# A change to a kernel

A Trainium2 kernel in raw Bass. Each change is traced through the code before it is run; then its result is given, and at the end why.

## The inputs

From the reference program:

~~~python
D_MODEL = 1024
BATCH = 1
SEQ = 256
DEPTH = 2
HEAD_DIM = 64
N_HEADS_A = 8
N_HEADS_B = 8
D_A = N_HEADS_A * HEAD_DIM
D_B = N_HEADS_B * HEAD_DIM
D_MIX = D_A + D_B
D_IN = 4 * D_A + 4 * D_B
SPLIT_POINTS = (D_A, 2 * D_A, 3 * D_A, 4 * D_A,
                4 * D_A + D_B, 4 * D_A + 2 * D_B, 4 * D_A + 3 * D_B)
DILATED_PATTERNS = ((128, 1), (512, 4), (2048, 16))
MOBA_BLOCK = 256
MOBA_TOPK = 3
MOBA_QCHUNK = 128
ROPE_THETA = 500000.0
ROPE_DIM = HEAD_DIM // 4
RMS_EPS = 1e-6
NEG_INF = -1e30
GRID_W = 64
CTX_LEN = 256
N_SUB = 3
D_FF = 2816
NA_HEADS = 8
NA_HEAD_DIM = 64
NA_KH = 8
NA_KW = 16
ML_HEADS = 4
ML_HEAD_DIM = 128
ML_CHUNK = 128
ROPE_THETA_2 = 10000.0
SG_CHUNK = 128
SG_WIDTH = 2048
SG_GROUPS = 8
NA_WIDTH = NA_HEADS * NA_HEAD_DIM
ML_WIDTH = ML_HEADS * ML_HEAD_DIM
MIX_WIDTH = NA_WIDTH + ML_WIDTH
N_GATES = 4 * ML_HEADS
P_EVEN = 3 * NA_WIDTH + 4 * ML_WIDTH + N_GATES
N_EVEN = (DEPTH + 1) // 2
N_ODD = DEPTH // 2
EPS = 1e-6
def setup_inputs(seed=0):
    out = dict(first_inputs(seed))
    for name, value in second_inputs(seed + 1).items():
        if name != "x":
            out[name + "_2"] = value
    return out
def setup_inputs(seed=0):
    import zlib
    import numpy as np
    out = dict(_drawn_inputs(seed))
    spreads = {}
    factors = {'pre_norm_gain': 3.022,
     'post_norm_gain': 3.651,
     'b_ada': 2.821,
     'b_mod_2': 2.726,
     'norm_g_2': 2.909,
     'na_rpb_2': 25.931,
     'ml_head_g_2': 22.818,
     'sg_ln_g_2': 8.0,
     'sg_ln_b_2': 41.68,
     'sg_b_s_2': 3.138}
    for name, (base, spread) in spreads.items():
        noise = np.random.default_rng([zlib.crc32(name.encode()), seed]).standard_normal(out[name].shape)
        drawn = base * np.exp(spread * noise) if base else spread * noise
        out[name] = jnp.asarray(drawn.astype(out[name].dtype))
    for name, factor in factors.items():
        out[name] = (out[name] * factor).astype(out[name].dtype)
    return out
~~~

## The kernel

This version passes the check below. Parts that the changes do not touch are left out, as marked.

~~~python
import itertools
from contextlib import ExitStack
import numpy as np
import concourse.bass as bass
from concourse import mybir
F32 = mybir.dt.float32
F32R = mybir.dt.float32r
I32 = mybir.dt.int32
ALU = mybir.AluOpType
ACT = mybir.ActivationFunctionType
AXX = mybir.AxisListType.X
D = 1024
# ... lines 13 to 17 left out
    out, at = {}, 0
# ... lines 19 to 24 left out
def shape_constants():
    c = np.zeros((128, NCONST), np.float32)
    def put(name, a):
        o, n = CO[name]
        c[:a.shape[0], o:o + n] = a.reshape(a.shape[0], n)
# ... lines 30 to 54 left out
    f = np.where(d >= 0, 0.0, NEG).astype(np.float32)
    r = np.where(d <= 0, 0.0, NEG).astype(np.float32)
    mlm = np.concatenate([f[:128], f[128:], r[:128], r[128:]], axis=1)
# ... lines 58 to 64 stand in the diff
        for k in range(k0, k1, 2):
            out.append((name, ix, k * 128, (n0,)))
    def ffn(l, f, halves):
# ... lines 68 to 81 left out
        for kind, g in (("k", 1), ("v", 1), ("g", 0), ("g", 1)):
# ... lines 83 to 87 left out
    for kind in PROJ2:
# ... lines 89 to 100 left out
W_B1, W_F00, W_MX, W_F01, W_F10, W_SG, W_F11, W_ALL = (0, 40), 80, 146, 182, 248, 314, 362, 428
STAGES = ("a0", "a1", "m00", "m01", "m02", "m10", "m11", "m12")
TARGETS = [s + k for s in STAGES for k in ("sh", "sc", "gt")] + ["x00sh", "x00sc", "x00gt", "x01sh", "x01sc"]
TG = {name: i for i, name in enumerate(TARGETS)}
# ... lines 105 to 117 left out
    at = {}
# ... lines 119 to 128 left out
VT = vector_times()
NHI, NHX, CTX_FROM, CTX_TO = 6, 2, 72, W_F01
NSLOT, NARENA, NCTX, NXC = 9, 7, 2, 2
# ... lines 132 to 138 stand in the diff
        before.append(max(held.get(b, -1), before[-1] if before else -1))
        held[b] = n
    return where, before
# ... lines 142 to 169 left out
def place_stream():
    kinds = ["base"] * NSLOT + ["arena"] * NARENA + ["ctx"] * NCTX + ["xc"] * NXC
    where, before, free, holder = {}, {}, [-2.0] * len(kinds), {}
# ... lines 173 to 178 left out
        free[s], holder[s] = r, item
# ... lines 180 to 184 left out
        self.name, self.sem, self.n, self.at, self.known = name, None, 0, {}, False
    def put(self, *what, by=1):
        self.n += by
        assert not self.known or self.at[what] == self.n, (self.name, what)
        assert self.known or what not in self.at, (self.name, what)
        self.at[what] = self.n
        return by
# ... lines 192 to 199 left out
class Engine:
    def __init__(self, e):
        self.e, self.seen = e, {}
    def wait_ge(self, signal, value):
        if value > self.seen.get(signal.name, 0):
            self.seen[signal.name] = value
            self.e.wait_ge(signal.sem, value)
    def mm(self, out, a, b, start, stop):
        return self.e.matmul(out, a, b, start=start, stop=stop)
    def tr(self, out, a, ident):
        return self.e.transpose(out, a, ident)
    def act(self, out, a, f, **kw):
        return self.e.activation(out, a, f, **kw)
    def tt(self, out, a, b, op):
        return self.e.tensor_tensor(out, a, b, op)
    def ts(self, out, a, s1, s2, op0, op1=None, **kw):
        if op1 is None:
            return self.e.tensor_scalar(out, a, s1, None, op0, **kw)
        return self.e.tensor_scalar(out, a, s1, s2, op0, op1, **kw)
    def stt(self, out, a, s, b, op0, op1):
        return self.e.scalar_tensor_tensor(out=out, in0=a, scalar=s, in1=b, op0=op0, op1=op1)
    def ttr(self, out, a, b, scale, op0, op1, accum, init):
        return self.e.tensor_tensor_reduce(out=out, in0=a, in1=b, scale=scale, scalar=init, op0=op0, op1=op1,
                                           accum_out=accum)
    def scan(self, out, a, b, init, op0, op1):
        return self.e.tensor_tensor_scan(out, a, b, init, op0, op1)
    def cp(self, out, a):
        return self.e.tensor_copy(out, a)
    def recip(self, out, a):
        return self.e.reciprocal(out, a)
    def sum(self, out, a):
        return self.e.reduce_sum(out, a, axis=AXX)
    def memset(self, out, v):
        return self.e.memset(out, v)
    def dma(self, out, a):
        return self.e.dma_start(out, a)
class Bank:
    def __init__(self, ap):
        self.ap, self.till = ap, ()
    def free(self):
        return [(s, s.of(*what)) for s, *what in self.till]
class Ring:
    def __init__(self, of):
        self.of, self.i = of, 0
    def take(self):
        b = self.of[self.i % len(self.of)]
        self.i += 1
        return b
def build(nc, I, out):
    ctx = ExitStack()
    with ctx:
        SB0, SB1 = 16512, 229312
        ctx.enter_context(nc.sbuf_tensor("sb_all", [128, (SB1 - SB0) // 4], F32))
        place = [SB0]
        def sb(name, shape, dt=F32, at=None):
            n = (4 * int(np.prod(shape[1:])) + 31) // 32 * 32
            if at is None:
                at = place[0]
                place[0] += n
            assert at + n <= SB1, (name, at + n - SB1)
            return nc.alloc_sbuf_tensor_at("sb_" + name, shape, dt, offset=at)
        signals = []
        def signal(name):
            s = Signal(name)
            s.sem = ctx.enter_context(nc.semaphore(name))
# ... lines 265 to 271 stand in the diff
            ring.append(sb(f"w{n}", [128, 2, 512], at=at))
            ring_r.append(sb(f"w{n}r", [128, 2, 512], F32R, at=at))
        for _ in range(NSLOT):
# ... lines 275 to 279 left out
        XN = sb("XN", [128, 2, D])
        ht_at = place[0]
        hTh, hTl = (sb(f"hT{i}", [128, 2, 8, 256], F32R) for i in "hl")
        HI_ = [sb(f"hi{i}", [128, 2, 512], F32R) for i in range(NHI)]
# ... lines 284 to 289 stand in the diff
        TM = [sb(f"tm{i}", [128, 512]) for i in range(2)]
        TM2 = sb("tmw", [128, 2, 512], at=tm_at)
        pg_at = place[0]
        CB = [G[2], sb("cb1", [128, D]), sb("cb2", [128, D])]
# ... lines 294 to 301 left out
        junk = sb("junk", [128, 128])
        ang, kk = (sb(x, [128, 2, 2, 8]) for x in ("ang", "kk"))
        rcs = sb("rcs", [128, 2, 2, 16])
# ... lines 305 to 310 stand in the diff
        arena = sb("arena", [128, AW])
        def at_arena(name, off, shape, dt=F32):
            return sb(name, shape, dt, at=arena_at + 4 * off)
# ... lines 314 to 329 left out
        HI, LO, USED, ACC = signal("high_part"), signal("low_part"), signal("tile_used"), signal("product")
        TRP, SCO, PVS, GBC = signal("transposed"), signal("scores"), signal("weighted"), signal("gate_rows")
        AE, EX, SQ = signal("act_out"), signal("exp"), signal("squares")
        DE, SMX, RES, MOD = signal("dve_out"), signal("masked"), signal("residual"), signal("modulation")
        PO = signal("pool_out")
        LD = {k: signal("load_" + k) for k in ("cb", "cb2", "cst", "cst2", "vec", "x", "pos", "xc", "blk", "small", "mlm", "nb0", "nb1",
# ... lines 336 to 351 left out
        BANK, ENDED = {}, {}
# ... lines 353 to 355 left out
        def done(s, *what):
            return s, s.of(*what)
# ... lines 358 to 447 left out
        def pe_gate(e, target, ring_):
            e.wait_ge(*modulated(target))
            for nh in range(2):
                b = BANK["gate", target, nh] = ring_.take()
                for f in b.free():
                    e.wait_ge(*f)
                for c4 in range(4):
                    c = nh * 4 + c4
                    m = e.mm(b.ap[:, c4 * 128:(c4 + 1) * 128], mods[:, TG[target], c:c + 1].to_broadcast([128, 128]),
                             ident, True, True)
                m.then_inc(GBC.sem, GBC.put(target, nh))
                b.till = ((AE, "gate", target, nh),)
# ... lines 460 to 465 left out
                    AE.sem, AE.put("gate", target, nh))
        NS = {s: i for i, s in enumerate(("a0", "a1", "m00", "cx0", "m01", "cx1", "m02", "m10", "m11", "m12", "fin",
# ... lines 468 to 496 left out
            e.tt(r, r, C("half")[:, 0:len(js)], ALU.pow).then_inc(PO.sem, PO.put("rstd", s, p))
        def dve_normalize(e, s, p, src, after=(), halves=(0, 1)):
# ... lines 499 to 522 left out
        def turned_rows(s, p, c2, h=None):
# ... lines 524 to 529 left out
        def act_turned(e, s, p, c2):
# ... lines 531 to 534 left out
            for h in range(2):
# ... lines 536 to 539 left out
                e.act(turned_rows(s, p, c2, h), src, ACT.Identity,
                      scale=mods[:, TG[n + "sc"], ch:ch + 1], bias=mods[:, TG[n + "sh"], ch:ch + 1]).then_inc(
# ... lines 542 to 600 left out
        def rows_turned(s):
            return [done(TRP, "norm", s, p, 3) for p in parts_of(s)]
# ... lines 603 to 607 left out
        def pe_unit(e, t, key, parts, at, banks, which, ready, first, last, used=True, terms="hla"):
# ... lines 609 to 644 left out
        def pe_transposes(e, key, src, c0, nch, ready, ring_, till):
            for c2 in range(nch // 2):
                b = BANK[(*key, c2)] = ring_.take()
                for f in b.free():
                    e.wait_ge(*f)
                for f in ready:
                    e.wait_ge(*f)
                for h in range(2):
                    for j in range(2):
                        c = c0 + (c2 * 2 + h) * 128
                        m = e.tr(b.ap[:, h * 256 + j * 128:h * 256 + j * 128 + 128], src[:, j, c:c + 128], ident)
                m.then_inc(TRP.sem, TRP.put(*key, c2))
                b.till = till(c2)
# ... lines 658 to 826 left out
                e.recip(r, r).then_inc(DE.sem, DE.put("recip", l, g, q))
# ... lines 828 to 836 left out
                         DE.sem, DE.put("O", l, g, q))
# ... lines 838 to 911 left out
        def act_edge1(e, l):
            s, hfree, p = edge(l)
            def squares(j):
                for nh in range(2):
                    e.wait_ge(*ended("o", l, nh, j))
                    e.act(product_rows(nh, j)[:, :], BANK["o", l, nh][j].ap[:, :], ACT.Square,
                          accum_out=ssq[:, NS[p], j, nh:nh + 1], scale=1 / 32).then_inc(SQ.sem, SQ.put(p, j, nh))
# ... lines 919 to 1080 left out
        def pool_start(e):
# ... lines 1082 to 1085 left out
            for i in (1, 2):
                e.dma(CB[i][:, :], I["cvec"][i:i + 1, :].partition_broadcast(128)).then_inc(
                    LD["cb2"].sem, LD["cb2"].put(i, by=16))
            e.dma(XC[:, :, :], I["ctx"].rearrange("(j p) d -> p j d", p=128)).then_inc(LD["xc"].sem, LD["xc"].put(0, by=16))
# ... lines 1090 to 1102 left out
            return up_tile(s, b0, b1, 0) + nh * (b1 - b0) + k
        def ffn_free(s, b0):
            if s == "m00" and b0 == 0:
# ... lines 1106 to 1112 stand in the diff
            w, l = HI_[HB[t]], ring_r[SLOT["w", t]]
            e.wait_ge(*done(HI, t))
            xs = range(lo // 128, (lo + n) // 128)
# ... lines 1116 to 1344 left out
        def act_ffn(e, s):
# ... lines 1346 to 1348 left out
            for i, (b0, b1) in enumerate(f["halves"]):
# ... lines 1350 to 1357 left out
                for nh in range(2):
                    for k in range(b1 - b0):
                        if down_tile(s, b0, b1, nh, k) <= tail:
                            act_tick(e, down_tile(s, b0, b1, nh, k))
                    if b1 == 11 and nh == 0:
                        for j in range(2):
# ... lines 1364 to 1370 stand in the diff
                    "m02": lambda: [done(USED, W_MX + 27)], "m10": lambda: [done(USED, W_F01 + 43)],
                    "m11": lambda: [done(USED, W_F10 + 43)], "m12": lambda: [done(USED, W_SG + 31)], "fin": lambda: []}[s]()
        def dve_ffn(e, s):
# ... lines 1374 to 1401 left out
        def dve_end(e, residual):
            for j in range(2):
                residual(j)
                dve_mean(e, "fin", j, [done(SQ, "fin", j, nh) for nh in range(2)])
                e.wait_ge(*done(PO, "rstd", "fin", j))
                e.wait_ge(*done(LD["fg"], 0))
                for nh in range(2):
                    c = slice(nh * 512, (nh + 1) * 512)
                    e.wait_ge(*done(SQ, "fin", j, nh))
                    e.stt(XN[:, j, c], X[:, j, c], rstd[:, NS["fin"], j:j + 1], PG[:, c], ALU.mult, ALU.mult).then_inc(
# ... lines 1412 to 1416 left out
        nqT, nkT, nv = carve(0, 4, 256), carve(1024, 4, 512), carve(3072, 4, 512)
        mqT, mkT, mv = carve(5120, 4, 256), carve(6144, 4, 512), carve(8192, 4, 512)
        sig = carve(10240, 2, 512)
        r_s = at_arena("r_s", 11264, [40, 512], F32R)
        r_a = carve(11264, 512)[0:8, :]
        NU = [carve(11776, 512), carve(12288, 512)]
# ... lines 1423 to 1433 stand in the diff
        NQ = {"mq": 2, "mk": 4, "mv": 4, "nk": 4, "nq": 2, "nv": 4, "o": 2}
# ... lines 1435 to 1452 stand in the diff
            return [f for half, _ in TURN[kind] for f in turned(kind, half)]
        def mx_tile(u):
            if u < 28:
# ... lines 1456 to 1464 left out
        def pe_mixer(e):
            pe_context_tail(e)
            AB.i = 0
            for u in range(32):
# ... lines 1469 to 1485 left out
                for what, i in MX.get(u, ()):
# ... lines 1487 to 1489 left out
                        pe_gates(e)
                    elif what == "t":
                        kind, half = i
# ... lines 1493 to 1499 stand in the diff
                        for f in b.free():
                            e.wait_ge(*f)
                        e.wait_ge(*done(DE, "r_b"))
                        for j in range(2):
                            m = e.tr(b.ap[:, j * 8:j * 8 + 8], r_b[:, j * 128:(j + 1) * 128], ident[0:8, 0:8])
                        m.then_inc(TRP.sem, TRP.put("pf"))
                        b.till = ((DE, "fcol"),)
                    elif what == "ml":
                        pe_mlstm(e, i)
# ... lines 1509 to 1517 stand in the diff
                    key, at, first, last = mx_tile(u)
                    pe_unit(e, W_MX + u, key, [cols_of(t) for t in myT[0]], at, BANK[key], (j,), split_ready("y", "mx", 0),
                            first, last, used=j == 1)
# ... lines 1521 to 1536 left out
            m.then_inc(ACC.sem, ACC.put("gates"))
# ... lines 1538 to 1550 left out
                e.act(r_a, r_f, ACT.Abs, bias=gb1).then_inc(AE.sem, AE.put("gs", 0))
                e.wait_ge(AE, AE.n)
                e.act(r_a, r_a, ACT.Exp, scale=-1.0).then_inc(AE.sem, AE.put("gs", 1))
                e.wait_ge(AE, AE.n)
                e.act(r_a, r_a, ACT.Ln, bias=1.0).then_inc(AE.sem, AE.put("gs", 2))
            if i == 2:
                e.wait_ge(*done(DE, "gs_a"))
                e.act(PGr[0:8, :], r_a, ACT.Copy).then_inc(AE.sem, AE.put("gs", 3))
                e.act(r_s[32:40, :], r_a, ACT.Copy).then_inc(AE.sem, AE.put("gs", 4))
        def dve_gate_sums(e, i):
# ... lines 1561 to 1567 left out
            if i == 0:
                e.wait_ge(*done(AE, "gs", 0))
                step(e.ts(r_f, r_f, gb1, 0.0, ALU.add, ALU.min), "gs_f")
            elif i == 1:
                e.wait_ge(*done(AE, "gs", 2))
# ... lines 1573 to 1576 left out
            else:
                scan(r_c, 0.0, 256, True, 2)
                scan(r_c, r_c[:, 256:257], 0, True, 3)
                step(e.ts(r_b, r_b, C("fsel")[0:8, 0:1], None, ALU.mult), "gs_b")
                step(e.stt(r_b, r_c, C("fsel")[0:8, 1:2], r_b, ALU.mult, ALU.add), "r_b")
                e.wait_ge(*done(AE, "r_i"))
# ... lines 1583 to 1599 stand in the diff
                            SCO.sem, SCO.put("ml", h, j))
# ... lines 1601 to 1607 stand in the diff
                        e.wait_ge(*done(AE, "gs", 4))
                        e.mm(b.ap[:, :], sel_r[:, r:r + 1].to_broadcast([40, 128]), r_s[:, :], True, True).then_inc(
                            SCO.sem, SCO.put("mA", h, d))
# ... lines 1611 to 1617 stand in the diff
                        for x in range(4):
                            m = e.tr(b.ap[:, x * 128:(x + 1) * 128], SG[j][:, x * 128:(x + 1) * 128], ident)
# ... lines 1620 to 1626 stand in the diff
                        e.wait_ge(*done(*mx_evac("mv", j)))
                    for j in range(2):
                        e.wait_ge(*done(AE, "mPT", h, j))
                        for x in range(4):
                            m = e.mm(b.ap[:, j * 128:(j + 1) * 128], TM[j][:, x * 128:(x + 1) * 128],
                                     mv[:, x, h * 128:(h + 1) * 128], x == 0, x == 3)
# ... lines 1633 to 1641 stand in the diff
                    for c in range(4):
                        e.act(SG[c][:, :], SG[c][:, :], ACT.Exp, bias=q[:, 4 + c:5 + c]).then_inc(EX.sem, EX.put("ml", h, c))
                    e.wait_ge(*done(DE, "mf", h))
                    e.act(q[:, 12:16], q[:, 12:16], ACT.Exp).then_inc(EX.sem, EX.put("ml", h, 4))
                elif ph == 2:
                    q = st_[:, h, :]
                    e.wait_ge(*done(DE, "mr", h))
                    for j in range(2):
                        e.act(SG[j][:, :], SG[j][:, :], ACT.Copy, scale=q[:, 16 + j:17 + j]).then_inc(
                            AE.sem, AE.put("mc", h, j))
                elif ph == 3:
                    for j in range(2):
                        e.wait_ge(*done(TRP, "ml", h, j))
                        if h:
                            e.wait_ge(*done(PVS, "ml", h - 1, j))
                        e.act(TM[j][:, :], BANK["mP", h, j].ap[:, :], ACT.Copy).then_inc(AE.sem, AE.put("mPT", h, j))
                elif ph == 4 and h is not None:
                    for j in range(2):
                        e.wait_ge(*done(DE, "mo", h, j))
                        e.wait_ge(AE, AE.n)
                        e.act(junk[:, :], y[:, j, 512 + h * 128:640 + h * 128], ACT.Square,
                              accum_out=hs[:, j * 4 + h:j * 4 + h + 1]).then_inc(AE.sem, AE.put("mh", h, j))
# ... lines 1664 to 1670 stand in the diff
                if ph == 0:
                    for d in range(2):
                        p = BANK["mA", h, d].ap
                        e.wait_ge(*done(SCO, "mA", h, d))
                        e.wait_ge(*done(LD["mlm"], 0))
                        for j in range(2):
                            c = d * 2 + j
                            u = SG[c]
                            if h and c < 2:
                                e.wait_ge(*done(TRP, "ml", h - 1, c))
                            elif h:
                                e.wait_ge(*done(DE, "mc", h - 1, c - 2))
                            else:
                                e.wait_ge(*done(DE, "A"))
                                e.wait_ge(*done(TRP, "pf"))
                            e.ts(u[:, 256:512], p[:, 256:512], 1.0, 0.0, ALU.mult, ALU.max,
                                 accum_out=mx[:, c:c + 1]).then_inc(DE.sem, DE.put("mU0", h, c))
# ... lines 1688 to 1691 left out
                    e.tt(mx, mx, nm, ALU.max).then_inc(DE.sem, DE.put("mm", h))
# ... lines 1693 to 1698 left out
                         ALU.subtract).then_inc(DE.sem, DE.put("mf", h))
# ... lines 1700 to 1719 left out
                elif ph == 4 and h is not None:
                    for f in rows_turned("cx1"):
                        e.wait_ge(*f)
                    for j in range(2):
                        e.wait_ge(*done(PVS, "ml", h, 1))
                        e.cp(y[:, j, 512 + h * 128:640 + h * 128], BANK["mO", h].ap[:, j * 128:(j + 1) * 128]).then_inc(
                            DE.sem, DE.put("mo", h, j))
                elif ph == 5:
                    e.wait_ge(*done(PO, "hr"))
                    for j in range(2):
                        e.wait_ge(*done(DE, "sig", j))
                        for h4 in range(4):
                            c = slice(512 + h4 * 128, 640 + h4 * 128)
                            m = e.stt(y[:, j, c], y[:, j, c], hr[:, j * 4 + h4:j * 4 + h4 + 1],
                                      sig[:, j, h4 * 128:(h4 + 1) * 128], ALU.mult, ALU.mult)
                            m.then_inc(DE.sem, DE.put("my", *(() if j * 4 + h4 == 7 else (j, h4))))
# ... lines 1736 to 1746 stand in the diff
                    SCO.sem, SCO.put("na", i))
# ... lines 1748 to 1781 stand in the diff
                    e.wait_ge(*done(PVS, "na", n - 2))
# ... lines 1783 to 1788 stand in the diff
                b, u, q = BANK["nS", i].ap, NU[i % 2], nst[:, h, j * 4:j * 4 + 4]
                if j == 0:
                    z = nb[h % 2].rearrange("p (a c) -> p a c", a=6)
                    e.wait_ge(*done(LD[f"nb{h % 2}"], h))
                    e.stt(z, z, 8.0, C("ncm").unsqueeze(1).to_broadcast([128, 6, 64]), ALU.mult, ALU.add).then_inc(
                        DE.sem, DE.put("na_nb", h))
                    e.wait_ge(DE, DE.n)
                if i >= 2:
# ... lines 1797 to 1828 stand in the diff
                key, at, first, last = mx_tile(u)
                if last and u < 28:
                    act_projected_mixer(e, PROJ2[u // 4])
                for what, i in MX.get(u, ()):
# ... lines 1833 to 1838 left out
                    elif what == "t":
                        kind, half = i
                        e.wait_ge(*done(TRP, "t", kind, half, 0))
                        e.act(TDST[kind][:, 0:2, half * 128:half * 128 + 256], pair(BANK["t", kind, half, 0]), ACT.Copy).then_inc(
                            AE.sem, AE.put("t", kind, half, 0))
# ... lines 1844 to 1856 left out
        def act_projected_mixer(e, kind):
            for j in range(NQ[kind]):
# ... lines 1859 to 1861 left out
                b = BANK["mx", kind][j].ap
                e.wait_ge(*ended("mx", kind, j))
                if kind in ("mv", "nv"):
# ... lines 1865 to 1871 stand in the diff
                        e.wait_ge(*f)
# ... lines 1873 to 1890 stand in the diff
                e.wait_ge(*ended("mx", kind, j))
                if kind in ("mv", "nv"):
                    e.wait_ge(*done(ACC, "gates"))
                    e.cp((mv if kind == "mv" else nv)[:, j, :], b[:, :]).then_inc(DE.sem, DE.put(*what))
                else:
                    for f in tq_free(kind, 2):
                        e.wait_ge(*f)
                    e.cp(TQ[dict(TURN[kind])[2]][:, j - 2, :], b[:, :]).then_inc(DE.sem, DE.put(*what))
            if kind in ("mq", "mk"):
                dve_axial(e, kind)
        def dve_axial(e, kind):
            v = TQ[dict(TURN[kind])[0]].rearrange("p j (h d t) -> p j h d t", h=4, t=2)
            for j in range(2):
# ... lines 1904 to 1909 left out
                for n, (a, b) in enumerate(((x1, co), (x2, si), (x1, si), (x2, co))):
                    e.tt(w4[n], a, b, ALU.mult).then_inc(DE.sem, DE.put("ax", kind, j, n))
                e.wait_ge(DE, DE.n)
                e.tt(x1, w4[0], w4[1], ALU.subtract).then_inc(DE.sem, DE.put("axial", kind, 2 * j))
                e.tt(x2, w4[2], w4[3], ALU.add).then_inc(DE.sem, DE.put("axial", kind, 2 * j + 1))
        def dve_mixer(e):
            dve_context_tail(e)
# ... lines 1917 to 1922 stand in the diff
                e.wait_ge(*done(PO, "gw"))
                e.cp(gwh[c], gsrc).then_inc(DE.sem, DE.put("gw", 2 * t))
                e.wait_ge(DE, DE.n)
                e.tt(gwl[c], gsrc, gwh[c].bitcast(F32), ALU.subtract).then_inc(DE.sem, DE.put("gw", 2 * t + 1))
            for u in range(33):
# ... lines 1928 to 1931 left out
                for what, i in MX.get(u, ()):
# ... lines 1933 to 1940 left out
                    elif what == "t":
                        kind, half = i
                        e.wait_ge(*done(TRP, "t", kind, half, 1))
                        e.cp(TDST[kind][:, 2:4, half * 128:half * 128 + 256], pair(BANK["t", kind, half, 1])).then_inc(
                            DE.sem, DE.put("t", kind, half, 1))
                    elif what == "pf":
                        e.wait_ge(*done(TRP, "pf"))
                        e.cp(fcol, BANK["pf"].ap[:, 0:16]).then_inc(DE.sem, DE.put("fcol"))
                    elif what == "ml":
                        dve_mlstm(e, i)
# ... lines 1951 to 1957 stand in the diff
                    dve_normalize(e, "cx1", 0, XC, rows_turned("m01"))
            def residual(j):
# ... lines 1960 to 1965 left out
        def pool_mixer(e):
            e.wait_ge(*done(USED, W_MX - 1))
            e.dma(gw, I["gw"].rearrange("p (k n) -> p k n", k=8)).then_inc(LD["small"].sem, LD["small"].put("gw", by=16))
            e.dma(hg, I["ml_head_g"].partition_broadcast(128)).then_inc(LD["small"].sem, LD["small"].put(1, by=16))
            LD["small"].at[(0,)] = LD["small"].n
            for i, z in enumerate((gwh, gwl)):
                m = e.memset(z[:, :, :].bitcast(F32), 0.0)
                m.then_inc(PO.sem, PO.put("gw", *((i,) if i == 0 else ())))
# ... lines 1974 to 1977 left out
            e.wait_ge(*done(DE, "xn", "cx1", 1, 1))
            e.dma(mlm.rearrange("p a b -> p (a b)"), I["mlm"][:, :]).then_inc(LD["mlm"].sem, LD["mlm"].put(0, by=16))
# ... lines 1980 to 1992 stand in the diff
                        s.sem, s.put(*((h,) if ph else (h, 0)), by=16))
            pool_edge(e, "m02")
# ... lines 1995 to 2118 left out
                e.tt(q[:, 7:8], q[:, 7:8], C("half")[:, 0:1], ALU.pow).then_inc(PO.sem, PO.put("ln", j))
# ... lines 2120 to 2149 left out
        def pool_program(e):
# ... lines 2151 to 2158 left out
            e.wait_ge(*done(MOD, "tile", len(MT) - 1))
            e.dma(PG[:, :], I["final_g"].partition_broadcast(128)).then_inc(LD["fg"].sem, LD["fg"].put(0, by=16))
            pool_rstd(e, "fin", 0)
# ... lines 2162 to 2168 stand in the diff
            for s in signals:
                s.n = 0
        begin()
# ... lines 2172 to 2182 left out
def kernel(**a):
# ... lines 2184 to 2188 left out
    def put(name, v):
        o, n = VO[name]
        vecs[:v.shape[0], o:o + n] = v
    bias = np.concatenate([a["b_ada"].reshape(2, 3, 1024), a["b_mod_2"].reshape(6, 3, 1024)])
    for i, kind in enumerate(("sh", "sc", "gt")):
# ... lines 2194 to 2226 left out
~~~

## The check

Each version is built for the chip and then run in the instruction-level simulator with its race detector on. The run must end, and the outputs must be finite and agree with the reference within bounds. A version can fail by a data race, a semaphore race, a deadlock, NaN or inf, wrong values, a read of memory that it has not written, or a refusal by the build. The simulator fills memory that was never written with NaN and refuses most reads of bytes that still belong to an earlier tile.

## Change 1, to the kernel above

~~~diff
--- before.py
+++ after.py
@@ -58,7 +58,7 @@
     return c, np.ascontiguousarray(blk), np.ascontiguousarray(mlm)
 BASE1 = dict(q=0, k=512, v=1024, g=1536)
 BASE2 = dict(nq=0, nk=512, nv=1024, mq=1536, mk=2048, mv=2560, o=3072)
-PROJ2 = ("mq", "mk", "mv", "nk", "nq", "nv", "o")
+PROJ2 = ("mq", "nq", "mk", "mv", "nk", "nv", "o")
 def weight_tiles():
     out = []
     def rows(name, ix, k0, k1, n0):
@@ -132,7 +132,7 @@
 def high_buffers():
     where, before, held = [], [], {}
     for n in range(W_ALL):
-        free = [b for b in range(NHI + NHX + 1) if b < NHI or b < NHI + NHX and (n < CTX_FROM or n >= CTX_TO + 4)
+        free = [b for b in range(NHI + NHX + 1) if b < NHI or b < NHI + NHX and (n < CTX_FROM or n >= W_MX + 30)
                 or b == NHI + NHX and W_F00 <= n < W_MX]
         b = min(free, key=lambda b: (held.get(b, -1), b))
         where.append(b)
@@ -265,7 +265,8 @@
             signals.append(s)
             return s
         bank = [Bank(ctx.enter_context(nc.psum_tensor(f"bank{i}", [128, 512], F32))) for i in range(8)]
-        AB, TB, ALLB, NB, HB3 = Ring(bank[:4]), Ring(bank[4:]), Ring(bank), Ring([bank[3], bank[0]]), Ring(bank[4:7])
+        AB, TB, ALLB, HB3 = Ring(bank[:4]), Ring(bank[4:]), Ring(bank), Ring(bank[4:7])
+        MS, MP = Ring(bank[4:6]), Ring(bank[6:])
         ring, ring_r = [], []
         def slot(at):
             n = len(ring)
@@ -284,6 +285,7 @@
         HI_ += [sb(f"hi{NHI + i}", [128, 2, 512], F32R, at=ht_at + 8192 + i * 4096) for i in range(NHX)]
         cst = sb("cst", [128, NCONST])
         vec = sb("vec", [128, NVEC])
+        g_at = place[0]
         G = [sb(f"G{i}", [128, D]) for i in range(3)]
         SG = [sb(f"sg{i}", [128, 512]) for i in range(4)]
         tm_at = place[0]
@@ -305,6 +307,7 @@
         stat = sb("stat", [128, 2, 2, 8, 4])
         st_, hs, nst, hr = sb("mlst", [128, 4, 24]), sb("mlhs", [128, 8]), sb("nast", [128, 8, 8]), sb("mlhr", [128, 8])
         sums = sb("sgsum", [128, 2, 8])
+        fcol = sb("fcol", [128, 16])[:, :]
         arena_at = place[0]
         AW = (SB1 - arena_at) // 4
         HI_.append(sb(f"hi{NHI + NHX}", [128, 2, 512], F32R, at=arena_at + 4 * 12288))
@@ -1106,7 +1109,7 @@
                 return [done(USED, W_B1[1] + 39), done(DE, "y", 1, 1, 1)]
             if b0:
                 return [done(USED, down_tile(s, 0, b0, 1, b0 - 1))]
-            return {"m02": lambda: [done(USED, W_MX + 35), done(DE, "O", "na", 15)],
+            return {"m02": lambda: [done(USED, W_MX + 35), done(DE, "O", "na", 1)],
                     "m10": lambda: [done(USED, W_F10 - 1)],
                     "m12": lambda: [done(USED, W_F11 - 1)]}[s]()
         def pe_up(e, t, key, banks, ns, lo, n, k0, ready, first, last, used, terms="hla"):
@@ -1364,7 +1367,7 @@
                             square(e, NEXT[s], X, j, 0, SQ, [done(RES, s, b0, j, 0), *rows_turned(s)])
             act_edge(e, NEXT[s], tail, (s, 6 if ns == 2 else 0), (1,), rows_turned(s), hT_free(NEXT[s]))
         def gate_row_free(s):
-            return {"m00": [(MOD, "tile", 47)], "m02": [(RES, "m00", 6, 1, 1)], "m10": [(DE, "na_bias", 7), (DE, "mf", 3)],
+            return {"m00": [(MOD, "tile", 47)], "m02": [(RES, "m00", 6, 1, 1)], "m10": [(SMX, "na", 15), (DE, "mf", 3)],
                     "m12": [(RES, "m02", 0, 1, 1)]}[s]
         def hT_free(s):
             return {"m00": lambda: [done(USED, W_B1[1] + 31)], "m01": lambda: [done(USED, W_F00 + 24 + 12 + 20 - 1)],
@@ -1423,11 +1426,11 @@
         gw, hg = carve(12288, 8, 16), carve(12800, 512)
         gwh, gwl = (at_arena(f"gw{x}", 3072 + i * 576, [128, 8, 72], F32R) for i, x in enumerate("hl"))
         nb = [G[0][:, i * 384:(i + 1) * 384] for i in range(2)]
-        fcol = G[0][:, 768:784]
+        rows3 = sb("rows3", [128, 3 * D], at=g_at)
         xcf = XC[:, :, :].rearrange("p a b -> p (a b)")
         mlm = xcf[:, 1024:2048].rearrange("p (a b) -> p a b", a=4)
         NP = [xcf[:, i * 512:(i + 1) * 512] for i in range(2)]
-        TQ = [xcf[:, 0:1024].rearrange("p (a b) -> p a b", a=2), sig]
+        TQ = [xcf[:, 0:1024].rearrange("p (a b) -> p a b", a=2), XN[:, :, 0:512]]
         r_i, r_f, r_b, r_c = (SG[i][0:8, :] for i in range(4))
         myT = [tuple(at_arena(f"myT{g}{x}", g * 5120 + i * 1024, [128, 4, 256], F32R) for i, x in enumerate("hl"))
                for g in range(2)]
@@ -1435,18 +1438,23 @@
         MXB = {kind: W_MX + 4 * i for i, kind in enumerate(PROJ2)}
         TURN = {"mq": [(0, 0)], "mk": [(0, 1), (2, 0)], "nk": [(0, 1), (2, 0)], "nq": [(0, 1)]}
         TDST = {"nq": nqT, "nk": nkT, "mq": mqT, "mk": mkT}
-        MX = {1: [("cx", 0)], 3: [("gates", 0)], 5: [("t", ("mq", 0)), ("gs", 0)], 6: [("gs", 1)], 7: [("gs", 2)],
-              9: [("t", ("mk", 2)), ("t", ("mk", 0))], 11: [("pf", 0)]}
-        for u in range(12, 28):
-            MX.setdefault(u, []).append(("ml", u - 12))
-        MX[19] = [("t", ("nk", 2)), ("t", ("nk", 0))] + MX[19]
-        MX[23] = [("t", ("nq", 0))] + MX[23]
+        MX = {5: [("cx", 0)], 6: [("t", ("mq", 0))], 7: [("gates", 0)], 8: [("gs", 0)], 9: [("t", ("nq", 0)), ("gs", 1)],
+              10: [("gs", 2)], 12: [("pf", 0), ("t", ("mk", 2)), ("t", ("mk", 0))]}
+        for h in range(4):
+            for u, ph in ((13, 0), (13, 1), (14, 2), (15, 3)):
+                MX.setdefault(u + 2 * h, []).insert(0 if ph == 3 else 9, ("ml", (h, ph)))
+        for h in range(4):
+            MX.setdefault(16 + 2 * h, []).append(("ml", (h, 4)))
+        MX[20].insert(0, ("t", ("nk", 0)))
+        MX[20].insert(0, ("t", ("nk", 2)))
+        MX[21] += [("na", 0)]
+        MX[22] += [("na", 1)]
         for i in range(4):
-            MX[24 + i].append(("na", i))
-        MX[27] += [("ml", 16), ("na", 4), ("ml", 17), ("na", 5), ("ml", 18), ("na", 6)]
-        for i in range(3):
-            MX[28 + i] = [("na", 7 + 2 * i), ("na", 8 + 2 * i)]
-        MX[30] += [("na", i) for i in range(13, 18)] + [("gate", 0), ("y", 0)]
+            for u in (24 + i, 28 + i):
+                MX[u] = [("na", 2 * u - 46), ("na", 2 * u - 45)]
+        MX[27] = [("na", 8), ("ml", (None, 5)), ("na", 9), ("na", 10), ("na", 11), ("ml", (None, 6))]
+        MX[28], MX[29], MX[30] = [("na", 12)], [("na", 13)], [("na", 14), ("na", 15)]
+        MX[31] += [("gate", 0), ("y", 0)]
         def turned(kind, half):
             return [done(AE, "t", kind, half, 0), done(DE, "t", kind, half, 1)]
         def all_turned(kind):
@@ -1493,7 +1501,7 @@
                         buf = TQ[dict(TURN[kind])[half]]
                         w = [done(DE, "axial", kind, 3)] if kind[0] == "m" and half == 0 else \
                             [done(*mx_evac(kind, half)), done(*mx_evac(kind, half + 1))]
-                        pe_transposes(e, ("t", kind, half), buf, 0, 4, w, TB,
+                        pe_transposes(e, ("t", kind, half), buf, 0, 4, w, MP if kind == "nk" else TB,
                                       lambda c2, i=i: ((DE if c2 else AE, "t", *i, c2),))
                     elif what == "pf":
                         b = BANK["pf"] = TB.take()
@@ -1509,9 +1517,9 @@
                     elif what == "na":
                         pe_neighbours(e, i)
                     elif what == "gate":
-                        pe_gate(e, "m01gt", TB)
+                        pe_gate(e, "m01gt", HB3)
                     elif what == "y":
-                        pe_transposes(e, ("y", "mx", 0), y, 0, 4, [done(DE, "O", "na", 15)], TB,
+                        pe_transposes(e, ("y", "mx", 0), y, 0, 4, [done(DE, "O", "na", 1)], HB3,
                                       lambda c2: ((DE, "y", "mx", 0, c2),))
             for j in range(2):
                 for u in range(32, 36):
@@ -1583,17 +1591,13 @@
                 step(e.tt(r_a, r_i, r_b, ALU.subtract), "gs_a")
                 e.wait_ge(*done(AE, "gs", 4))
                 e.tt(r_s[0:8, :], r_a, PGr[0:8, :].bitcast(F32), ALU.subtract).then_inc(DE.sem, DE.put("A"))
-        def ml_phases(i):
-            if i < 16:
-                return ([(i // 4 - 1, 4)] if i % 4 == 0 and i else []) + [(i // 4, i % 4)]
-            return [(3, 4)] if i == 16 else [(None, i - 12)]
         def pe_mlstm(e, i):
-            for h, ph in ml_phases(i):
+            for h, ph in (i,):
                 if ph == 0:
                     for f in all_turned("mq") + all_turned("mk"):
                         e.wait_ge(*f)
                     for j in range(2):
-                        b = BANK["mS", h, j] = TB.take()
+                        b = BANK["mS", h, j] = MS.take()
                         for f in b.free():
                             e.wait_ge(*f)
                         e.mm(b.ap[:, :], mqT[:, h, j * 128:(j + 1) * 128], mkT[:, h, :], True, True).then_inc(
@@ -1601,7 +1605,7 @@
                         b.till = ((DE, "mp", h, 2 + j),)
                     for d in range(2):
                         r = 2 * h + d
-                        b = BANK["mA", h, d] = TB.take()
+                        b = BANK["mA", h, d] = MP.take()
                         for f in b.free():
                             e.wait_ge(*f)
                         e.wait_ge(*done(DE, "A"))
@@ -1611,7 +1615,7 @@
                         b.till = ((DE, "mU", h, d * 2 + 1),)
                 elif ph == 3:
                     for j in range(2):
-                        b = BANK["mP", h, j] = TB.take()
+                        b = BANK["mP", h, j] = MP.take()
                         for f in b.free():
                             e.wait_ge(*f)
                         e.wait_ge(*done(DE, "mc", h, j))
@@ -1620,7 +1624,7 @@
                         m.then_inc(TRP.sem, TRP.put("ml", h, j))
                         b.till = ((AE, "mPT", h, j),)
                 elif ph == 4 and h is not None:
-                    b = BANK["mO", h] = TB.take()
+                    b = BANK["mO", h] = MP.take()
                     for f in b.free():
                         e.wait_ge(*f)
                     for j in range(4):
@@ -1633,9 +1637,9 @@
                         m.then_inc(PVS.sem, PVS.put("ml", h, j))
                     b.till = ((DE, "mo", h, 1),)
                 elif ph == 6:
-                    pe_transposes(e, ("y", "mx", 1), y, 512, 4, [done(DE, "my")], TB, lambda c2: ((DE, "y", "mx", 1, c2),))
+                    pe_transposes(e, ("y", "mx", 1), y, 512, 4, [done(DE, "my")], HB3, lambda c2: ((DE, "y", "mx", 1, c2),))
         def act_mlstm(e, i):
-            for h, ph in ml_phases(i):
+            for h, ph in (i,):
                 if ph == 1:
                     q = st_[:, h, :]
                     e.wait_ge(*done(DE, "mn", h))
@@ -1664,7 +1668,7 @@
                 elif ph == 6:
                     act_split(e, ("y", "mx", 1), myT[1], 4, [done(SCO, "ml", 3, 1)])
         def dve_mlstm(e, i):
-            for h, ph in ml_phases(i):
+            for h, ph in (i,):
                 if h is not None:
                     q = st_[:, h, :]
                     mx, nm, den, fl_, rn = (q[:, n * 4:n * 4 + 4] for n in range(5))
@@ -1736,11 +1740,10 @@
                 elif ph == 6:
                     dve_split(e, ("y", "mx", 1), myT[1], 4)
         def pe_neighbours(e, i):
-            ring_ = NB if i < 4 else TB
             if i < 16:
                 h, j = i // 2, i % 2
                 pr, po = h // 2, 64 * (h % 2)
-                b = BANK["nS", i] = ring_.take()
+                b = BANK["nS", i] = HB3.take()
                 for f in b.free() + all_turned("nq") + all_turned("nk"):
                     e.wait_ge(*f)
                 e.mm(b.ap[:, :], nqT[po:po + 64, pr, j * 128:(j + 1) * 128], nkT[po:po + 64, pr, :], True, True).then_inc(
@@ -1748,34 +1751,30 @@
                 b.till = ((SMX, "na", i),)
             if 1 <= i <= 16:
                 n = i - 1
-                b = BANK["nP", n] = ring_.take()
+                b = BANK["nP", n] = HB3.take()
                 for f in b.free():
                     e.wait_ge(*f)
                 e.wait_ge(*done(EX, "na", n))
                 for x in range(4):
                     m = e.tr(b.ap[:, x * 128:(x + 1) * 128], NU[n % 2][:, x * 128:(x + 1) * 128], ident)
                 m.then_inc(TRP.sem, TRP.put("na", n))
-                b.till = ((DE if n % 2 else AE, "nPT", n),)
+                b.till = ((AE, "nPT", n),)
             if i >= 2:
                 n = i - 2
-                h = n // 2
-                b = BANK["nO", n] = ring_.take()
-                for f in b.free():
-                    e.wait_ge(*f)
-                e.wait_ge(*done(DE if n % 2 else AE, "nPT", n))
+                h, o = n // 2, n % 2 * 256 + n // 2 % 4 * 64
+                b = bank[7]
+                if n % 8 == 0:
+                    for f in b.free():
+                        e.wait_ge(*f)
+                e.wait_ge(*done(AE, "nPT", n))
                 for j in range(4):
                     e.wait_ge(*done(*mx_evac("nv", j)))
                 for x in range(4):
-                    m = e.mm(b.ap[:, 0:64], NP[n % 2][:, x * 128:(x + 1) * 128], nv[:, x, h * 64:h * 64 + 64], x == 0, x == 3)
+                    m = e.mm(b.ap[:, o:o + 64], NP[n % 2][:, x * 128:(x + 1) * 128], nv[:, x, h * 64:h * 64 + 64], x == 0, x == 3)
                 m.then_inc(PVS.sem, PVS.put("na", n))
-                b.till = ((DE, "O", "na", n),)
+                b.till = ((DE, "O", "na", n // 8),)
         def act_neighbours(e, i):
-            if i < 16:
-                h, j = i // 2, i % 2
-                q, u = nst[:, h, j * 4:j * 4 + 4], NU[i % 2]
-                e.wait_ge(*done(DE, "na_min", i))
-                e.act(u, u, ACT.Exp, scale=-1.0, bias=q[:, 2:3], accum_out=q[:, 3:4]).then_inc(EX.sem, EX.put("na", i))
-            if 1 <= i <= 16 and i % 2:
+            if 1 <= i <= 16:
                 n = i - 1
                 e.wait_ge(*done(TRP, "na", n))
                 if n >= 2:
@@ -1783,6 +1782,14 @@
                 else:
                     e.wait_ge(*done(TRP, "t", "nk", 2, 1))
                 e.act(NP[n % 2], BANK["nP", n].ap[:, :], ACT.Copy).then_inc(AE.sem, AE.put("nPT", n))
+            if i < 16:
+                h, j = i // 2, i % 2
+                q, u = nst[:, h, j * 4:j * 4 + 4], NU[i % 2]
+                e.wait_ge(*done(SMX, "na", i))
+                e.act(u, u, ACT.Exp, scale=-1.0, bias=q[:, 2:3], accum_out=q[:, 3:4]).then_inc(EX.sem, EX.put("na", i))
+        def na_bias(h, j):
+            at = h % 2 * 384 + (2 - 2 * j) * 64
+            return rows3[:, at:at + 2 * (768 - at)].rearrange("p (a b) -> p a b", a=2)[:, :, 0:256]
         def dve_neighbours(e, i):
             if i < 16:
                 h, j = i // 2, i % 2
@@ -1797,32 +1804,21 @@
                     e.wait_ge(*done(TRP, "na", i - 2))
                 else:
                     e.wait_ge(*done(DE, "gw", 3))
+                e.wait_ge(*done(PO, "zeros"))
                 e.wait_ge(*done(SCO, "na", i))
-                e.ttr(u[:, 0:256], b[:, 0:256], nb[h % 2][:, (2 - 2 * j) * 64:(6 - 2 * j) * 64], -0.125, ALU.add, ALU.min,
-                      q[:, 0:1], 3.0e38).then_inc(DE.sem, DE.put("na_bias", *((h,) if j else (h, 0))))
-                e.ts(u[:, 256:512], b[:, 256:512], -0.125, 3.0e38, ALU.mult, ALU.min, accum_out=q[:, 1:2]).then_inc(
+                v = lambda z: z.rearrange("p (a b) -> p a b", a=2)
+                e.ttr(v(u), v(b[:, :]), na_bias(h, j), -0.125, ALU.add, ALU.min, q[:, 2:3], 3.0e38).then_inc(
                     SMX.sem, SMX.put("na", i))
-                e.wait_ge(*done(SMX, "na", i))
-                e.tt(q[:, 2:3], q[:, 0:1], q[:, 1:2], ALU.min).then_inc(DE.sem, DE.put("na_min", i))
-            if 1 <= i <= 16:
-                n = i - 1
-                if n % 2:
-                    e.wait_ge(*done(TRP, "na", n))
-                    if n >= 2:
-                        e.wait_ge(*done(PVS, "na", n - 2))
-                    else:
-                        e.wait_ge(*done(TRP, "t", "nk", 2, 1))
-                    e.cp(NP[n % 2], BANK["nP", n].ap[:, :]).then_inc(DE.sem, DE.put("nPT", n))
-                q = nst[:, n // 2, n % 2 * 4 + 3:n % 2 * 4 + 4]
-                e.wait_ge(*done(EX, "na", n))
-                e.recip(q, q).then_inc(DE.sem, DE.put("na_recip", n))
-            if i >= 2:
-                n = i - 2
-                h, j = n // 2, n % 2
-                e.wait_ge(*done(PVS, "na", n))
-                e.wait_ge(*done(DE, "na_recip", n))
-                e.ts(y[:, j, h * 64:h * 64 + 64], BANK["nO", n].ap[:, 0:64], nst[:, h, j * 4 + 3:j * 4 + 4], None,
-                     ALU.mult).then_inc(DE.sem, DE.put("O", "na", n))
+            if i in (9, 17):
+                g = i // 8 - 1
+                r = nst[:, g * 4:g * 4 + 4, :].rearrange("p h (j x) -> p j h x", j=2)[:, :, :, 3]
+                e.wait_ge(*done(EX, "na", g * 8 + 7))
+                e.recip(r, r).then_inc(DE.sem, DE.put("na_recip", g))
+                e.wait_ge(DE, DE.n)
+                e.wait_ge(*done(PVS, "na", g * 8 + 7))
+                e.tt(y[:, :, g * 256:g * 256 + 256].rearrange("p j (h d) -> p j h d", d=64),
+                     bank[7].ap[:, :].rearrange("p (j h d) -> p j h d", j=2, h=4),
+                     r.unsqueeze(3).to_broadcast([128, 2, 4, 64]), ALU.mult).then_inc(DE.sem, DE.put("O", "na", g))
         def act_mixer(e):
             for u in range(33):
                 act_tick(e, W_MX + u)
@@ -1865,7 +1861,6 @@
                     e.wait_ge(*done(ACC, "gates"))
                     e.act((mv if kind == "mv" else nv)[:, j, :], b[:, :], ACT.Copy).then_inc(AE.sem, AE.put(*what))
                 elif kind == "o":
-                    e.wait_ge(*done(TRP, "t", "nq", 0, 1))
                     e.act(sig[:, j, :], b[:, :], ACT.Tanh, scale=0.5).then_inc(AE.sem, AE.put(*what))
                 else:
                     for f in tq_free(kind, 0):
@@ -1873,18 +1868,15 @@
                     e.act(TQ[dict(TURN[kind])[0]][:, j, :], b[:, :], ACT.Copy).then_inc(AE.sem, AE.put(*what))
         def tq_free(kind, half):
             return {("mq", 0): lambda: [*rows_turned("cx1"), done(DE, "xn", "cx1", 1, 1)],
-                    ("mk", 0): lambda: [done(USED, W_MX - 1)],
-                    ("mk", 2): lambda: [done(TRP, "t", "mq", 0, 1)], ("nk", 0): lambda: [done(TRP, "t", "mk", 0, 1)],
-                    ("nk", 2): lambda: [done(TRP, "t", "mk", 2, 1)], ("nq", 0): lambda: [done(TRP, "t", "nk", 0, 1)]}[kind, half]()
+                    ("nq", 0): lambda: rows_turned("cx1"),
+                    ("mk", 0): lambda: [done(TRP, "t", "nq", 0, 1)], ("mk", 2): lambda: [done(TRP, "t", "mq", 0, 1)],
+                    ("nk", 0): lambda: [done(TRP, "t", "mk", 0, 1)], ("nk", 2): lambda: [done(TRP, "t", "mk", 2, 1)]}[kind, half]()
         def dve_projected_mixer(e, kind):
             for j in range(NQ[kind]):
                 s, *what = mx_evac(kind, j)
                 if kind == "o":
                     e.wait_ge(*done(s, *what))
-                    e.ts(sig[:, j, :], sig[:, j, :], 0.5, 0.5, ALU.mult, ALU.add).then_inc(DE.sem, DE.put("sig0", j))
-                    e.wait_ge(DE, DE.n)
-                    e.wait_ge(*done(LD["small"], 1))
-                    e.tt(sig[:, j, :], sig[:, j, :], hg, ALU.mult).then_inc(DE.sem, DE.put("sig", j))
+                    e.stt(sig[:, j, :], sig[:, j, :], 1.0, hg, ALU.add, ALU.mult).then_inc(DE.sem, DE.put("sig", j))
                 if s is not DE:
                     continue
                 b = BANK["mx", kind][j].ap
@@ -1917,6 +1909,8 @@
             e.wait_ge(*done(LD["small"], 0))
             for f in gw_free():
                 e.wait_ge(*f)
+            e.wait_ge(*done(LD["small"], 1))
+            e.ts(hg, hg, 0.5, None, ALU.mult).then_inc(DE.sem, DE.put("half_gain"))
             for t in range(2):
                 c = (slice(None), slice(None), slice(64 * t, 64 * t + 8))
                 gsrc = gw.rearrange("p k (r t) -> p k r t", t=2)[:, :, :, t]
@@ -1951,7 +1945,7 @@
                     elif what == "na":
                         dve_neighbours(e, i)
                     elif what == "y":
-                        e.wait_ge(*done(DE, "O", "na", 15))
+                        e.wait_ge(*done(DE, "O", "na", 1))
                         dve_split(e, ("y", "mx", 0), myT[0], 4)
                 if u == 0:
                     dve_mean(e, "cx1", 0, squares_done("cx1"))
@@ -1980,13 +1974,14 @@
             for h in range(8):
                 if h == 0:
                     e.wait_ge(*done(RES, "ctx", 6, 1, 1))
+                    e.memset(rows3[:, 768:1024], 0.0).then_inc(PO.sem, PO.put("zeros"))
                 if h == 4:
                     e.wait_ge(*done(AE, "mh", 3, 1))
                     e.ts(hr[:, :], hs[:, :], 1.0 / 128, 1e-6, ALU.mult, ALU.add).then_inc(PO.sem, PO.put("hr0"))
                     e.wait_ge(PO, PO.n)
                     e.tt(hr[:, :], hr[:, :], C("half")[:, 0:1].to_broadcast([128, 8]), ALU.pow).then_inc(PO.sem, PO.put("hr"))
                 if h >= 2:
-                    e.wait_ge(*done(DE, "na_bias", h - 2))
+                    e.wait_ge(*done(SMX, "na", 2 * h - 3))
                 for ph in range(2):
                     s = LD[f"nb{h % 2}"]
                     e.dma(nb[h % 2][ph * 64:ph * 64 + 64, :], I["na_rpb"][:, h, (1 - ph) * 64:(7 - ph) * 64]).then_inc(
@@ -2162,7 +2157,7 @@
             pool_rstd(e, "fin", 1)
         def begin():
             cursor.update(hi=0, lo=0)
-            for r in (AB, TB, ALLB, NB, HB3):
+            for r in (AB, TB, ALLB, HB3, MS, MP):
                 r.i = 0
             for b in bank:
                 b.till = ()
~~~

### Trace

1. Hunks in order.
   - PROJ2 becomes mq, nq, mk, mv, nk, nv, o. The extra high buffers 6 and 7 reopen at tile W_MX+30.
   - Ring NB goes; MS is banks 4-5 and MP is banks 6-7, beside TB (4-7) and HB3 (4-6). `g_at`, a private `fcol` and the `rows3` view over G[0..2] are added. TQ[1] moves from `sig` to XN[:, :, 0:512].
   - The MX timetable is rewritten. Mixer work moves to MS, MP and HB3.
   - Neighbour outputs pack into bank 7. ACT makes every nPT copy. One masked min covers 512 columns, using a zero strip. Reciprocals and scaling run once per 8 units.
   - The `sig` arithmetic folds 0.5 into `hg`. Pool gains the "zeros" memset, and its waits change to SMX.

2. Timetable by hand.
   - 13: (0,0),(0,1). 14: (0,2). 15: (0,3),(1,0),(1,1). 16: (1,2),(0,4). 17: (1,3),(2,0),(2,1). 18: (2,2),(1,4). 19: (2,3),(3,0),(3,1).
   - 20: nk2, nk0, (3,2),(2,4). 21: (3,3), na 0. 22: (3,4), na 1.
   - The loop writes 24..31 with na 2..17, and 27 is then replaced by na 8, ml 5, na 9, 10, 11, ml 6. 28: na 12. 29: na 13. 30: na 14, 15. 31: na 16, 17, gate, y.
   - Each of na 0..17 appears once, and each (h, ph) once. Assigning 24 and later drops nothing, since ml entries end at 22.

3. High buffers. Do tiles 176 and 177 overwrite context rows in hTh[:,1] (ht_at+8192) while PE still reads them? The context products are mk, mv, nk and nv, which end at unit 23 = tile 169. Six buffers cycle up to tile 175, so `held` for 175 is 169, and `before[-1]` carries 169 into 176. The bound names exactly the last context tile, and `o` has two row blocks only. The reopening is exact, without slack.

4. The mq evacuation. ACT at u=3 waits `rows_turned("cx1")`, and PE now turns those rows at u=5, not u=1. Can PE reach u=5? It needs the high and low parts of tiles W_MX+4 and possibly +5, which `act_tick` and its DVE partner issue. Those bodies are left out. The ACT loop ends at `range(33)` while products run to unit 35, and six or more high buffers exist, so work ahead of u is consistent with the print but not shown. The four turns of one part need banks 4-7 only, so they need no evacuation of their own. No cycle is established here.

5. TQ reuse.
   - nq goes to XN's lower half after `rows_turned("cx1")`, so the DVE writes and PE reads are over.
   - mk0 waits for TRP nq (u=9, evacuated at 11), and mk2 for TRP mq (u=6).
   - nk0 and nk2 wait for TRP mk0 and mk2 (u=12, evacuated at 19).
   - If y shares XN, the ml writes land at 512 and up. The lower half is first written by O 0, after scores that waited for all nk turns. That closes it.
   - `sig` loses its TRP wait, but it no longer stages rows; `ended("mx","o",j)` follows every earlier PE read.

6. MP banks. mA0=6,7; mP0=6,7; mA1=6,7; mO0=6; mP1=7,6; mA2=7,6; mO1=7; mP2=6,7; mA3=6,7; nk2=6,7; nk0=6,7; mO2=6; mP3=7,6; mO3=7. Each take waits on the bank object's latest `till`, and these objects are shared by all rings.
   - At u=15, mA(1,0) waits for AE mPT(0,0), which ACT issues in entry (0,3) before (1,0).
   - At u=20, mO2 waits for AE t nk0, second in ACT's list, after nk2.
   - mS3 leaves banks 4-5 with a wait on DE mp.
   - No bank wait points to later work on its own engine.

7. Delayed ph 4. TM[j] is rewritten at (h,3) after PVS(h-1), which PE issues one u earlier. SG[0..1] waits for TRP of the previous head, SG[2..3] for DE mc, and statistics are per head. DVE ph 2 is left out of the print.

8. Bank 7 as output. `o = n%2*256 + n//2%4*64`: n=0→0, 1→256, 7→448. For n=0 the wait is DE mo 3 (DVE, u=22). For n=8 at i=10 it is DE O 0, which DVE makes at i=9 after PVS 7. PE issues PVS 7 at i=9, so no cycle. Does `start` at x==0 destroy neighbours? The Trainium skill's PSUM page says first_mm clears bits over the bank but keeps data; each four-step group finishes before the next begins, so no partial sum is lost. HB3 excludes bank 7, and gate and y moved off TB, so DVE's read meets no PE write there.

9. HB3 rotation: nS0=a, nS1=b, nP0=c, nS2=a, nP1=b, nS3=c. nS3 waits for nPT 0, made by ACT at i=1. ACT at i copies P(i-1) before exp(i); PE's P(i-1) needs only exp(i-1). DVE rewrites NU after TRP i-2. At i=16 and 17 nothing refers to a missing score. No deadlock.

10. Fused min. `at` is 128 or 0 for even h and 512 or 384 for odd h; the second row of the view starts at at+(768-at)=768 every time. So columns 0..255 take the bias and 256..511 the strip. Who writes the strip? Pool's `e.memset(rows3[:, 768:1024], 0.0)`, after RES ctx 6; DVE waits PO "zeros". `fcol` has left those bytes. The view's unused part may cross into G[1], but 0:256 drops it. One input is PSUM and one SBUF, which is legal. The min of both halves equals the former two-step min, and q[:,2:3] is what exp reads under SMX.

11. Bias refill. h>=2 waits SMX 2h-3: h=2→1, h=7→11, the second reader of head h-2. The later gate row waits SMX 15. Pool's h=4 wait on mh 3 is met at u=22, before na 8 at u=27.

12. Scaling. r has shape [128,2,4] at x=3, and the bank view is (j h d); both match `o`. EX and PVS waits precede their reads, and `wait_ge(DE, DE.n)` covers the recip read-after-write, which the Trainium skill's VectorE page says the drain does not. Output free dims are 2,4,64, with one PSUM input.

13. `sig`: (tanh+1)·(hg/2) equals (0.5·tanh+0.5)·hg. `half_gain` runs after LD small 1, and the DE wait in the gw loop covers it. It runs once.

14. pf at 12 follows gs 2 at 10, and mk's turns follow its u=11 axial. y mx 1 at 27 comes after ml 5. `fcol` adds 64 bytes; the total cannot be formed.

15. Weighing. No race, stale read or illegal operand follows from printed lines. The residual risks are the u=3/u=5 inversion of step 4, whose look-ahead is unseen, and the 64 bytes. The riskiest new access is bank 7's packed output, closed by the n%8 wait on DE O and by DVE's PVS wait. The forecast is a pass.

Verdict before the run: it passes the check (chance of passing: 79 in 100).

### Result

The version read memory that it had not written, or went out of bounds.

~~~text
RuntimeError: Attempt to read data for sbuf tensor sb_rows3_154 (id: 112) accessed memory that's potentially conflicting with
  - sb_G0_82 (line 260, 
~~~

## Trying a fix

The message says that a read through `sb_rows3_154` meets bytes that still belong to `sb_G0_82`; it is cut after "line 260", so further owners may be missing. `rows3` is allocated at `g_at`, over G[0]. Change 1 added it and made `na_bias` read it, but left `nb` as slices of `G[0]`. Pool's DMAs and DVE's `e.stt(z, z, 8.0, ...)` therefore write the bias as G0. For h=0, j=0 the `ttr` reads columns 128..383 and 768..1023 of `rows3`: the first run is G0's, only the second was written as `rows3`, by the memset. Waits cannot cure that. Bias and strip need one owner; G[0] alone is too narrow for the unsliced view of `na_bias`, 1152 columns from 128. So `nb` should be cut from `rows3`. The new `fcol` and TQ[1] use one handle each.

~~~diff
--- before.py
+++ after.py
@@ -1426,6 +1426,6 @@
         gw, hg = carve(12288, 8, 16), carve(12800, 512)
         gwh, gwl = (at_arena(f"gw{x}", 3072 + i * 576, [128, 8, 72], F32R) for i, x in enumerate("hl"))
-        nb = [G[0][:, i * 384:(i + 1) * 384] for i in range(2)]
         rows3 = sb("rows3", [128, 3 * D], at=g_at)
+        nb = [rows3[:, i * 384:(i + 1) * 384] for i in range(2)]
         xcf = XC[:, :, :].rearrange("p a b -> p (a b)")
         mlm = xcf[:, 1024:2048].rearrange("p (a b) -> p a b", a=4)
~~~

Every write and read of columns 0..1023 from the bias loads to the last score now goes through `rows3`, so the refused read has one owner. Addresses, waits and the space total are unchanged. The later gate row should write all of G0 before its readers. The risk is a fault hidden behind this one: the rewritten timetable, the packed bank 7, or left-out waits tuned to the old order. A pass is more likely than not. Chance of passing: 70 in 100.

The patched version passed the check.

The run confirms that one handle for bias and strip passes the check; the patched version was not run on a chip. Addresses, waits and timetable are unchanged, so the patch only quiets the check and gives up nothing. One number is false: "1152 columns from 128". `at:at + 2 * (768 - at)` gives 1280 there, still wider than G[0]. That the later gate row "should write all of G0" rests on left-out lines.

## Why change 1 failed

The deciding rule comes from the check: most reads of bytes that still belong to an earlier tile are refused, and the `ttr`'s read of the bias is one. Ordering does not help, since the waits on `LD`, `DE.n` and "zeros" stand before the read. Before the change, the `ttr` read `nb[h % 2]` itself, so writer and reader shared one tensor. By the code's arithmetic and waits only the checker objects; a chip is not run.

The trace in hindsight. Step 10 went wrong. It asked "Who writes the strip?" and closed on Pool's memset, but never asked who writes the other 256 columns of the same operand, or under which name. Step 1 had already called `rows3` a "view over G[0..2]", although `sb(..., at=g_at)` reaches `nc.alloc_sbuf_tensor_at` and makes a new tensor.

The printed line `nb = [G[0][:, i * 384:(i + 1) * 384] for i in range(2)]`, set beside `return rows3[:, at:at + 2 * (768 - at)]`, shows one name written and another read.

Of step 15's "No race, stale read or illegal operand", the last part falls with step 10, because the check refuses the `ttr`'s bias operand; the run shows no race and no stale value. Its forecast of a pass falls too. The offsets 128, 0, 512 and 384, and the common second start at 768, recount correctly. The look-ahead doubt of step 4 was no fault: the patched version keeps that timetable and passes.

To carry over. When a change adds a second allocation at the address of live tensors, check for every block read there, through the new tensor or an old one, that its last writer used the same tensor as the reader. Correct addresses and waits alone do not satisfy this checker.
